# A change to a kernel

A Trainium2 kernel in Tile. Each change is traced through the code before it is run; then its result is given, and at the end why.

## The inputs

From the reference program:

~~~python
D_MODEL = 1024
BATCH = 1
SEQ = 256
DEPTH = 2
CTX_LEN = 256
GRID_W = 64
HEAD_DIM = 64
BRANCH_W = D_MODEL // 2
ATT_HEADS = BRANCH_W // HEAD_DIM
ATT_KV_HEADS = 2
ATT_GROUP = ATT_HEADS // ATT_KV_HEADS
WINDOW = 128
BLOCK = 128
ROPE_BASE = 10000.0
NEG_INF = -1e30
RWKV_HEADS = BRANCH_W // HEAD_DIM
RWKV_W = RWKV_HEADS * HEAD_DIM
W_LORA = 64
A_LORA = 64
G_LORA = 128
DECAY_SCALE = 0.606531
GN_EPS = 64e-5
S5_W = BRANCH_W
S5_GROUP_CH = 16
S5_GROUPS = S5_W // S5_GROUP_CH
S5_STATE = 64
D_FF = 2816
FFN_RES = 0.5
N_BRANCH = 3
N_MOD = 9
ALPHA = (2.0 * DEPTH) ** 0.25
BETA = (8.0 * DEPTH) ** -0.25
LN_EPS = 1e-6
ATT_Q = ATT_HEADS * HEAD_DIM
ATT_KV = ATT_KV_HEADS * HEAD_DIM
ATT_IN = ATT_Q + 2 * ATT_KV
RWKV_IN = 3 * RWKV_W + 2 * W_LORA + A_LORA + G_LORA
N_IN = ATT_IN + RWKV_IN + S5_W + N_BRANCH * D_MODEL
F32 = jnp.float32
kernel_name = 'hybrid_dit_gqa_rwkv7_s5_block'
~~~

The reference program's inputs, by name, type and shape:

~~~text
x: float32 [1, 256, 1024]
c: float32 [1, 1024]
ctx: float32 [1, 256, 1024]
c_ctx: float32 [1024]
w_ada: float32 [2, 1024, 9216]
b_ada: float32 [2, 9216]
ln_g: float32 [2, 3, 1024]
ln_b: float32 [2, 3, 1024]
ffn_w_in: float32 [2, 2, 1024, 5632]
ffn_w_out: float32 [2, 2, 2816, 1024]
w_in: float32 [2, 1024, 6208]
attn_sink: float32 [2, 8]
rwkv_mu: float32 [2, 1856]
rwkv_w0: float32 [2, 2, 512]
rwkv_w2: float32 [2, 2, 64, 512]
rwkv_a0: float32 [2, 512]
rwkv_a2: float32 [2, 64, 512]
rwkv_g2: float32 [2, 128, 512]
rwkv_k_k: float32 [2, 512]
rwkv_k_a: float32 [2, 512]
rwkv_r_k: float32 [2, 8, 64]
rwkv_gn_g: float32 [2, 512]
rwkv_gn_b: float32 [2, 512]
s5_a_re: float32 [2, 2, 32, 64]
s5_a_im: float32 [2, 2, 32, 64]
s5_log_step: float32 [2, 2, 32]
s5_b_re: float32 [2, 32, 64, 16]
s5_b_im: float32 [2, 32, 64, 16]
s5_c_re: float32 [2, 32, 16, 64]
s5_c_im: float32 [2, 32, 16, 64]
s5_d: float32 [2, 512]
s5_glu_w: float32 [2, 512, 512]
s5_glu_b: float32 [2, 512]
branch_proj: float32 [2, 3, 512, 1024]
w_out: float32 [2, 1024, 1024]
~~~

## The kernel

This version passes the check below. Parts that the changes do not touch are left out, as marked.

~~~python
import math
from contextlib import ExitStack, nullcontext
import numpy as np
import concourse.bass as bass
import concourse.tile as tile
from concourse import mybir
from concourse._compat import with_exitstack
F32 = mybir.dt.float32
F32R = mybir.dt.float32r
AF = mybir.ActivationFunctionType
ALU = mybir.AluOpType
PSUM = bass.MemoryType.PSUM
DRAM = bass.MemoryType.DRAM
D = 1024
SEQ = 256
DEPTH = 2
# ... lines 17 to 21 left out
P = 128
HIGH = 3000
class Ctx:
    def __init__(self, ctx, tc):
        self.tc, self.nc = tc, tc.nc
        nc = self.nc
        self.cp = ctx.enter_context(tc.tile_pool(name="consts", bufs=1))
        self.up = ctx.enter_context(tc.tile_pool(name="u", bufs=16))
        self.tp = ctx.enter_context(tc.tile_pool(name="tiny", bufs=2))
        self.dp = ctx.enter_context(tc.tile_pool(name="dram", bufs=1, space=DRAM))
        self.uid = 0
        self.mm = None
    def pools(self, es, name, slots, wbufs, nacc):
        self.ps = es.enter_context(self.tc.tile_pool(name=f"ps_{name}", bufs=3, space=PSUM, reuse_waits="tile"))
        self.nacc = nacc
# ... lines 37 to 42 stand in the diff
        return self.sp.tile([P, 512], F32, name=self.n(base), tag="late", bufs=12)
    def load_x(self, src, after=None):
        nc, xt = self.nc, []
        for i in range(4):
            xt.append([self.late("x") for _ in range(2)])
            if src[i] is not None:
                for h in range(2):
                    nc.sync.dma_start(xt[i][h], src[i][:, h * 512:h * 512 + 512])
        return xt
    def uslot(self, dtype=F32R, base="u"):
        return self.up.tile([P, 512], dtype, name=self.n(base), tag="u")
    def n(self, base):
        self.uid += 1
        return f"{base}_{self.uid}"
# ... lines 57 to 63 stand in the diff
        return self.ps.tile([P, 512], F32, name=self.n("pt"), tag="pt", bufs=8 - self.nacc)
    def raw(self):
        return self.wp.tile([P, 1024], F32, name=self.n("wr"), tag="wr", bufs=self.wb[0])
    def split_w(self, raw, n=1024):
        nc = self.nc
        hi = self.wp.tile([P, 1024], F32R, name=self.n("wh"), tag="wh", bufs=self.wb[1])
        lo = self.wp.tile([P, 1024], F32R, name=self.n("wl"), tag="wl", bufs=self.wb[2])
        nc.scalar.copy(hi[:, :n], raw[:, :n])
        nc.vector.tensor_tensor(lo[:, :n], raw[:, :n], hi.bitcast(F32)[:, :n], ALU.subtract)
# ... lines 73 to 77 left out
        nc.tensor.matmul(ps, wh, xl, start=False, stop=False)
# ... lines 79 to 81 left out
    def rsqrt(self, out, var, eps):
        nc = self.nc
        shape = list(out.shape)
        t = self.tp.tile(shape, F32, name=self.n("rs"), tag="rs")
        e = self.tp.tile(shape, F32, name=self.n("re"), tag="re")
# ... lines 87 to 89 left out
def ada(k, w_ada_l, b_ada_l, cond, groups, dst, rows_dram):
    nc = k.nc
    for chunks in groups:
        ps = k.tmp()
# ... lines 94 to 99 left out
        for kk in range(8):
            ws = []
# ... lines 102 to 110 left out
        rows = k.wp.tile([P, 512], F32, name=k.n("mrow"), tag="mrow", bufs=1)
# ... lines 112 to 114 left out
        pt = k.tmp()
# ... lines 116 to 123 left out
    st = k.tp.tile([P, 2, 6], F32, name=k.n("bs"), tag="bs", bufs=4)
# ... lines 125 to 134 left out
def modulate_T(k, xt, mods, shift, scale, streams=(0, 1)):
# ... lines 136 to 168 left out
    def __init__(self, k, xt, gates, g_row, b_row, res):
        self.k, self.xt, self.gates = k, xt, gates
        self.res = res
        self.g = bcast_rows(k, g_row, "g_bc")
        self.b = bcast_rows(k, b_row, "b_bc")
        self.st = {}
# ... lines 175 to 183 left out
    def finish(self, i):
        k, nc = self.k, self.k.nc
        ag, r = ln_aggr(k, self.st[i])
        for h in range(2):
            x = self.xt[i][h]
            nc.vector.tensor_scalar(x, x, ag[:, 0:1], r, ALU.subtract, ALU.mult)
            nc.vector.tensor_tensor(x, x, self.g[h], ALU.mult)
            nc.vector.tensor_tensor(x, x, self.b[h], ALU.add)
def ffn(k, side, before, mods, mrows, base, w1, w2, g_row, b_row, u, nstream=2):
# ... lines 193 to 198 left out
        pss = []
# ... lines 200 to 209 left out
        sg = k.slot(base="sg")
# ... lines 211 to 223 left out
def down(k, r, hh, hl, w, nstream):
# ... lines 225 to 227 left out
    for half in range(2):
        accs = [k.acc() for _ in range(nt)]
        for f2 in range(nf // 2):
            raw = k.raw()
            nc.sync.dma_start(raw.rearrange("p (f n) -> p f n", f=2), wv[:, 2 * f2:2 * f2 + 2, half * 512:half * 512 + 512])
            wh, wl = k.split_w(raw)
            for i in range(nt):
                tk = slice(i * P, (i + 1) * P)
                for j in range(2):
                    f = 2 * f2 + j
                    sl = slice(j * 512, j * 512 + 512)
                    first, last = f == 0, f == nf - 1
# ... lines 240 to 249 left out
C = 64
NCH = 8
PF = dict(mu=0, w0=15, a0=23, kk=27, ka=31, rk=35, gg=39, gb=43, d=47, gl=51)
NPF = 55
def load_pf(k, l, a):
    nc = k.nc
    rows = k.tp.tile([NPF, P], F32, name=k.n("pfr"), tag="pfr", bufs=1)
# ... lines 257 to 265 left out
    pt = k.tmp()
    nc.tensor.transpose(pt[:, :NPF], rows, k.ident[:NPF, :NPF])
    pf = k.tp.tile([P, NPF + 19], F32, name=k.n("pf"), tag="pf", bufs=2)
# ... lines 269 to 273 left out
def gemm_T(k, u, w, c0, n=128, tok=512):
    nc = k.nc
    uh, ul = u
    wv = w.rearrange("(k p) n -> p k n", p=P)
    out = []
    for c in range(c0, c0 + n, P):
        raw = k.raw()
        nc.sync.dma_start(raw.rearrange("p (k n) -> p k n", k=8), wv[:, :, c:c + P])
        wh, wl = k.split_w(raw)
        ps = k.acc()
        for kk in range(8):
            sl = slice(kk * P, (kk + 1) * P)
            k.mm3(ps[:, :tok], wh[:, sl], wl[:, sl], uh[kk][:, :tok], ul[kk][:, :tok], kk == 0, kk == 7)
        out.append(ps)
# ... lines 288 to 299 stand in the diff
    return o
class Rwkv:
    def __init__(self, k, l, a, u, w_in, pf, ctx_out):
        self.k, self.l, self.a, self.u, self.w, self.pf, self.ctx_out = k, l, a, u, w_in, pf, ctx_out
        nc = k.nc
        self.ns = ns = 1 + ctx_out
        self.tok = tok = 256 * ns
        zw, = gemm_T(k, u, w_in, ATT_IN + 1536, P)
        self.wlo = shift_mix(k, zw, pf, 12, tag=("lo", 3))
        nc.scalar.activation(self.wlo, self.wlo, AF.Tanh)
        za, = gemm_T(k, u, w_in, ATT_IN + 1664, P)
        self.alo = shift_mix(k, za, pf, 13, tag=("lo", 3))
        zg, = gemm_T(k, u, w_in, ATT_IN + 1728, P, tok)
        self.glo = shift_mix(k, zg, pf, 14, ns, tag=("lo", 3))
        nc.scalar.activation(self.glo[:, :tok], self.glo[:, :tok], AF.Sigmoid)
        self.yd = k.dp.tile([512, 512], F32, name=k.n("rwy"), tag=f"rwy{l}")
    def col(self, name, i):
        c = PF[name] + i
        return self.pf[:, c:c + 1]
# ... lines 319 to 337 stand in the diff
        ss = k.tmp()
        nc.tensor.matmul(ss, k.ones_bd, sq, start=True, stop=True)
        nc.scalar.activation(sq, ss, AF.Sqrt, bias=k.eps12)
        nc.vector.reciprocal(sq, sq)
        nc.vector.tensor_tensor(kk, kk, sq, ALU.mult)
        pa = k.tmp()
# ... lines 344 to 350 stand in the diff
        yield
        t = k.s("tm", 3)
        nc.vector.scalar_tensor_tensor(t[:, :tok], r[:, :tok], self.col("rk", p), kx[:, :tok], ALU.mult, ALU.mult)
        pb = k.tmp()
        nc.tensor.matmul(pb[:, :tok], k.ones_bd, t[:, :tok], start=True, stop=True)
        bonus = k.s("bo", 2)
        nc.vector.tensor_tensor(bonus[:, :tok], pb[:, :tok], v[:, :tok], ALU.mult)
        AR, BK = [], []
        pc = k.tp.tile([P, 2, NCH], F32, name=k.n("pc"), tag="pc", bufs=2)
        ch = lambda ap: ap.rearrange("p (n c) -> p n c", c=C)
        for d in range(2):
# ... lines 362 to 374 stand in the diff
            last = cum.rearrange("p (s n c) -> p s n c", s=2, c=C)[:, :, :, C - 1]
            nc.gpsimd.tensor_copy(pc[:, d].rearrange("p (s n) -> p s n", s=2), last if d else last[:, ::-1])
            ar, bk = [None, None], [None, None]
            for st in range(2):
                if d == 0:
                    pos = slice(256, 512) if st == 0 else slice(0, 256)
                    at = pos
                else:
                    pos = slice(0, 256) if st == 0 else slice(256, 512)
                    at = slice(511, 255, -1) if st == 0 else slice(255, None, -1)
# ... lines 385 to 400 left out
    def batch(self, pr):
        k, nc = self.k, self.k.nc
        AR, BK = pr["AR"], pr["BK"]
        G = [[k.sp.tile([P, 8, 128], F32, name=k.n("G"), tag="G", bufs=4) for _ in range(2)] for _ in range(2)]
        Gv = lambda u, h: G[u // 8][h][:, u % 8]
        for st in range(2):
            gw = 128 if st or self.ctx_out else 64
# ... lines 408 to 419 left out
        for st in range(2):
# ... lines 421 to 438 left out
        for X in (X0T, X0):
# ... lines 440 to 447 left out
        for st in range(2):
            for n2 in range(2):
                z = k.s("Z", 4)
                for d in range(2):
                    pv = k.tmp()
                    for j in range(2):
                        n = 2 * n2 + j
                        tok = (0 if st else 4) + (3 - n if d else n)
# ... lines 456 to 460 left out
                    zv = z.rearrange("p (n d h c) -> p n d h c", n=2, d=2, h=2)
                    p4 = pv[:, :256].rearrange("p (n h c) -> p n h c", n=2, h=2)
                    if d:
                        vt = k.sp.tile([P, 256], F32, name=k.n("vt"), tag="vt", bufs=2)
                        nc.scalar.copy(vt.rearrange("p (h n c) -> p n h c", n=2, h=2)[0:64, :, 0], p4[0:64, :, 0])
                        nc.scalar.copy(vt.rearrange("p (h n c) -> p n h c", n=2, h=2)[64:128, :, 1], p4[64:128, :, 1])
                        pv = k.tmp()
# ... lines 468 to 490 left out
        for st in range(2):
# ... lines 492 to 512 left out
            W1 = k.s("X", 4)
            nc.vector.tensor_tensor(u8(W1), u8(ps), mb(k.m32), ALU.mult)
            ps = mm(of(W1), X1T)
            X2 = k.s("X2", 3)
            nc.vector.tensor_tensor(X2, X1T, ps, ALU.subtract)
            X2T.append(X2)
            yield
        pr.update(G=Gv, BT=BT, Z=Z, T=X2T)
# ... lines 521 to 527 stand in the diff
            for n in range(4):
                Z = pr["Z"][2 * st + n // 2].rearrange("p (n d h c) -> p n d h c", n=2, d=2, h=2)[:, n % 2]
                BT = lambda d, h: pr["BT"][st][h][:, (2 * n + d) * C:(2 * n + d) * C + C]
                u0 = 8 * st + 2 * n
                py = k.tmp()
                for d in range(2):
                    for h in range(2):
                        rows, opp = slice(64 * h, 64 * h + 64), slice(64 - 64 * h, 128 - 64 * h)
                        o_ = py[opp, d * C:(d + 1) * C]
# ... lines 537 to 540 left out
                Y = k.sp.tile([P, 128], F32, name=k.n("Y"), tag="Y", bufs=2)
# ... lines 542 to 549 left out
                for h in range(2):
                    rows = slice(64 * h, 64 * h + 64)
                    src = pu[rows, :128].rearrange("p (d c) -> p d c", d=2)
# ... lines 553 to 556 left out
                last = st == 1 and n == 3
# ... lines 558 to 572 left out
                if out:
# ... lines 574 to 582 left out
                    for d in range(2):
                        c = ((3 - n if d else n) + (0 if st else 4)) * C
                        src = po[:, d * C:(d + 1) * C]
                        if d:
                            src = src[:, ::-1]
# ... lines 588 to 593 left out
    def finish(self, pr):
        k, nc, p, n = self.k, self.k.nc, pr["p"], self.tok
        o = pr["o"]
        pm = k.tmp()
        nc.tensor.matmul(pm[:, :n], k.ones_bd, o[:, :n], start=True, stop=True)
        dv = k.s("tm", 3)
        nc.vector.scalar_tensor_tensor(dv[:, :n], pm[:, :n], -1.0 / 64, o[:, :n], ALU.mult, ALU.add)
        nc.scalar.activation(o[:, :n], dv[:, :n], AF.Square)
        pv = k.tmp()
        nc.tensor.matmul(pv[:, :n], k.ones_bd, o[:, :n], start=True, stop=True)
        nc.scalar.activation(o[:, :n], pv[:, :n], AF.Sqrt, bias=k.epsgn, scale=1.0 / 64)
        nc.vector.reciprocal(o[:, :n], o[:, :n])
        nc.vector.tensor_tensor(dv[:, :n], dv[:, :n], o[:, :n], ALU.mult)
        nc.vector.tensor_scalar(dv[:, :n], dv[:, :n], self.col("gg", p), self.col("gb", p), ALU.mult, ALU.add)
        nc.gpsimd.tensor_tensor(dv[:, :n], dv[:, :n], pr["bonus"][:, :n], ALU.add)
        lg = k.sp.tile([P, P], F32, name=k.n("lg"), tag="lg", bufs=2)
        nc.sync.dma_start(lg, self.a["rwkv_g2"][self.l][:, p * P:(p + 1) * P])
        pg = k.tmp()
        nc.tensor.matmul(pg[:, :n], lg, self.glo[:, :n], start=True, stop=True)
        nc.vector.tensor_tensor(dv[:, :n], dv[:, :n], pg[:, :n], ALU.mult)
        nc.sync.dma_start(self.yd[p * P:(p + 1) * P, :n], dv[:, :n])
# ... lines 615 to 624 stand in the diff
            yield from it
# ... lines 626 to 631 stand in the diff
    nc.scalar.copy(hi[:, :n], v[:, :n])
    nc.gpsimd.tensor_tensor(lo[:, :n], v[:, :n], hi.bitcast(F32)[:, :n], ALU.subtract)
    return hi, lo
def rwkv_consts():
    s = np.arange(128)[:, None] % 64
    t = np.arange(64)[None, :]
    gm = np.concatenate([(s < t), (s <= t)], 1)
    m16 = (s // 32 == t // 32) & (s // 16 % 2 == 1) & (t // 16 % 2 == 0)
# ... lines 640 to 645 left out
def setup_consts(k, arr, table):
    nc = k.nc
    n = arr.shape[1]
    t = k.cp.tile([P, n], F32, name="cst", tag="cst")
    nc.sync.dma_start(t, arr)
    off = 0
# ... lines 652 to 679 left out
    V = k.nc.vector
# ... lines 681 to 692 left out
def s5_tables(k, l, a, res):
    nc = k.nc
    tab = k.dp.tile([P, 32, 5, 128], F32, name=k.n("s5tab"), tag=f"s5tab{l}")
    slot = k.late
# ... lines 697 to 699 left out
    are, aim, mag, th, t1, t2, lr, li = (n6[:64, i] for i in range(8))
# ... lines 701 to 707 left out
    V, G = nc.vector, nc.gpsimd
# ... lines 709 to 742 left out
    pt = k.tmp()
# ... lines 744 to 748 left out
    pr, pi = (t[:, :288].rearrange("p (n g) -> p n g", g=32) for t in (pwr, pwi))
# ... lines 750 to 760 left out
    l8 = k.l8[l]
# ... lines 762 to 767 left out
    for x, src in enumerate((pr, pi)):
# ... lines 769 to 778 left out
    for x, src in ((Br, "s5_b_re"), (Bi, "s5_b_im")):
# ... lines 780 to 784 left out
    for src in ("s5_c_re", "s5_c_im"):
# ... lines 786 to 789 left out
        pt = k.tmp()
        for q in range(4):
            nc.tensor.transpose(pt[:, q * 128:q * 128 + 128], c4[:, q], k.ident)
        ct = slot("s5ct")
# ... lines 794 to 800 left out
    for blk in range(16):
        g0 = blk * 2
        gs = slice(g0, g0 + 2)
# ... lines 804 to 820 left out
        for gi in range(2):
# ... lines 822 to 830 left out
        for gi in range(2):
# ... lines 832 to 839 left out
        for gi in range(2):
            nc.scalar.dma_start(ed[g0 + gi], e[32 * gi:32 * gi + 16, :240])
        ws = [half("s5wi") for _ in range(2)]
# ... lines 843 to 850 left out
        pt = k.tmp()
# ... lines 852 to 859 left out
    for t in range(8):
        last = nc.sync.dma_start(tab[16 * t:16 * t + 16, :, 0, :], ed[:, :, (7 - t) * 16:(7 - t) * 16 + 128].rearrange("g c x -> c g x"))
    res.update(tab=tab, last=last)
    yield
class S5:
    def __init__(self, k, l):
        self.k, self.l = k, l
        self.ud = k.dp.tile([8, 512, 64], F32, name=k.n("s5u"), tag="s5u", bufs=1)
        self.yd = k.dp.tile([8, 512, 64], F32, name=k.n("s5y"), tag="s5y", bufs=1)
    def put_u(self, q, ps):
        k, nc = self.k, self.k.nc
# ... lines 871 to 964 stand in the diff
            for i in range(4):
                nc.tensor.matmul(ps[:, :n], gw[i][:, q * P:(q + 1) * P], ge[i][:, :n], start=(i == 0), stop=(i == 3))
            s = k.slot(base="s5sg")
            nc.scalar.activation(s[:, :n], ps[:, :n], AF.Sigmoid, bias=pf[:, PF["gl"] + q:PF["gl"] + q + 1])
            nc.vector.tensor_tensor(s[:, :n], s[:, :n], ge[q][:, :n], ALU.mult)
            out.append(s)
        return out
NEG = -8e30
def att_consts():
    d = np.arange(128)
    R = np.zeros((128, 128), np.float32)
    for m in d:
        if m % 32 < 16:
            R[m + 16, m] = -1.0
        else:
            R[m - 16, m] = 1.0
    n = 16
    inv = (np.float32(10000.0) ** (-np.arange(n, dtype=np.float32) / np.float32(n))).astype(np.float32)
    t = np.arange(SEQ)
    row, col = (t // 64).astype(np.float32), (t % 64).astype(np.float32)
    pos = np.where((d % 64 < 32)[:, None], row[None, :], col[None, :]).astype(np.float32)
    ang = (pos * inv[d % 16][:, None]).astype(np.float32)
# ... lines 987 to 1062 stand in the diff
        with k.tc.high_priority(offset=ahead):
            if next(main, StopIteration) is StopIteration:
                break
        due += ratio
        while due >= 1.0:
            due -= 1.0
# ... lines 1069 to 1075 stand in the diff
    w_in = a["w_in"][l]
# ... lines 1077 to 1121 stand in the diff
            for f2 in range(4):
                raw = k.raw()
                nc.sync.dma_start(raw.rearrange("p (k n) -> p k n", k=4), wv[:, :, f2 * 256:f2 * 256 + 256])
                wh, wl = k.split_w(raw)
                for j in range(2):
                    f = 2 * f2 + j
                    sg = k.slot(base="sg")
                    nc.scalar.dma_start(sg[:, :tok], gd[b * 8 + f, :, :tok])
                    ps = k.acc()
                    for kk in range(4):
                        sl = slice(kk * 256 + j * P, kk * 256 + j * P + P)
                        k.mm3(ps[:, :tok], wh[:, sl], wl[:, sl], parts[kk][0][:, :tok], parts[kk][1][:, :tok], kk == 0, kk == 3)
                    if not done:
                        nc.vector.tensor_tensor(m[f][:, :tok], sg[:, :tok], ps[:, :tok], ALU.mult)
                    else:
# ... lines 1137 to 1152 stand in the diff
        r = Residual(k, xt, gates, a["ln_g"][l, 1], a["ln_b"][l, 1], 1.0)
        down(k, r, [p[0] for p in parts], [p[1] for p in parts], a["w_out"][l], ns)
        u = modulate_T(k, xt, mods, 6, 7, range(ns))
        spill(xt, 2 * ns)
        return u
def full(tc, cst, acst, a, out):
    nc = tc.nc
    with ExitStack() as ctx:
        k = Ctx(ctx, tc)
        setup_consts(k, cst[0], cst[1])
        k.l8 = [k.cp.tile([P, 2, 2, 32], F32, name=f"l8_{i}", tag=f"l8_{i}") for i in range(DEPTH)]
# ... lines 1164 to 1169 left out
        mods = [k.cp.tile([P, 2, 72], F32, name=f"mods{i}", tag=f"mods{i}") for i in range(DEPTH)]
        mrows = [k.dp.tile([2, 9 * D], F32, name=f"mrows{i}", tag=f"mrows{i}") for i in range(DEPTH)]
        xd = k.dp.tile([4, P, D], F32, name="xd", tag="xd")
        k.pf = [None] * DEPTH
        tabs = [None] * DEPTH
# ... lines 1175 to 1182 left out
        def spill(xt, n):
# ... lines 1184 to 1187 left out
        for l in range(DEPTH):
            ctx_out = l < DEPTH - 1
            with ExitStack() as es:
# ... lines 1191 to 1200 left out
                def side(f):
                    next(tg, None)
                    next(ag, None)
                    next(ag, None)
                def before(l=l):
                    for _ in ag:
                        pass
                    for _ in tg:
                        pass
                    tabs[l] = res["tab"]
                    with tc.issue_after(getattr(res["last"], "ins", res["last"])):
                        return k.load_x(xdram if l else xin)
# ... lines 1213 to 1221 stand in the diff
                def side(f):
                    next(ag, None)
                    next(ag, None)
                def before(l=l):
                    for _ in ag:
                        pass
                    return k.load_x(src)
                xt = ffn(k, side, before, mods[l], mrows[l], 6, a["ffn_w_in"][l, 1], a["ffn_w_out"][l, 1], a["ln_g"][l, 2], a["ln_b"][l, 2], u, 1 + ctx_out)
                if ctx_out:
# ... lines 1231 to 1254 left out
        tables.append((put(name, arr), [(n, p.shape[1]) for n, p in parts]))
# ... lines 1256 to 1260 left out
~~~

## The check

Each version is built for the chip and then run in the instruction-level simulator with its race detector on. The run must end, and the outputs must be finite and agree with the reference within bounds. A version can fail by a data race, a semaphore race, a deadlock, NaN or inf, wrong values, a read of memory that it has not written, or a refusal by the build. The simulator fills memory that was never written with NaN and refuses most reads of bytes that still belong to an earlier tile. Tile gives a tile its slot at its first write; tiles of one tag take their slots in the order in which the code first writes them, while other ready work may be reordered; a deadlock over slots is found when the kernel is built.

## Change 1, to the kernel above

~~~diff
--- before.py
+++ after.py
@@ -37,6 +37,8 @@
         self.sp = es.enter_context(self.tc.tile_pool(name=f"s_{name}", bufs=slots, reuse_waits="tile"))
         self.wp = es.enter_context(self.tc.tile_pool(name=f"w_{name}", bufs=2, reuse_waits="tile"))
         self.wb = wbufs
+    def q(self, tag, bufs):
+        return self.qp.tile([P, 512], F32, name=self.n(tag), tag=tag, bufs=bufs)
     def s(self, tag, bufs, dtype=F32):
         return self.sp.tile([P, 512], dtype, name=self.n(tag), tag=tag, bufs=bufs)
     def late(self, base):
@@ -57,7 +59,7 @@
     def slot(self, dtype=F32, base="s"):
         return self.sp.tile([P, 512], dtype, name=self.n(base), tag="s")
     def big(self, n, base):
-        return self.sp.tile([P, n], F32, name=self.n(base), tag=f"{base}", bufs=2)
+        return self.qp.tile([P, n], F32, name=self.n(base), tag=base, bufs=1)
     def acc(self):
         return self.ps.tile([P, 512], F32, name=self.n("acc"), tag="acc", bufs=self.nacc)
     def tmp(self):
@@ -288,12 +290,12 @@
     return out
 def shift_mix(k, ps, pf, row, ns=2, tag=None):
     nc = k.nc
-    zm = k.sp.tile([P, 2, 258], F32, name=k.n("zm"), tag="zm", bufs=2)
+    zm = k.qp.tile([P, 2, 258], F32, name=k.n("zm"), tag="zm", bufs=2)
     nc.gpsimd.memset(zm[:, :, 0:1], 0.0)
     nc.gpsimd.memset(zm[:, :, 257:258], 0.0)
     p2 = ps.rearrange("p (s t) -> p s t", s=2)[:, :ns]
     nc.scalar.activation(zm[:, :ns, 1:257], p2, AF.Copy, scale=pf[:, NPF + row:NPF + row + 1])
-    o = k.s(*tag)
+    o = (k.q if tag[0] == "z" else k.s)(*tag)
     o2 = o.rearrange("p (s t) -> p s t", s=2)[:, :ns]
     nc.vector.scalar_tensor_tensor(o2, p2, pf[:, row:row + 1], zm[:, :ns, 0:256], ALU.mult, ALU.add)
     nc.gpsimd.tensor_tensor(o2, o2, zm[:, :ns, 2:258], ALU.add)
@@ -319,19 +321,19 @@
     def prep(self, p, res):
         k, nc, pf, tok, ns = self.k, self.k.nc, self.pf, self.tok, self.ns
         cs = slice(p * P, (p + 1) * P)
-        lw = k.sp.tile([P, 2, P], F32, name=k.n("lw"), tag="lw", bufs=2)
+        lw = k.qp.tile([P, 2, P], F32, name=k.n("lw"), tag="lw", bufs=2)
         nc.sync.dma_start(lw[:, 0], self.a["rwkv_w2"][self.l].rearrange("d r c -> (d r) c")[:, cs])
         nc.sync.dma_start(lw[:64, 1], self.a["rwkv_a2"][self.l][:, cs])
         zk, = gemm_T(k, self.u, self.w, ATT_IN + 512 + p * P, P)
-        kx = shift_mix(k, zk, pf, 4 + p, tag=("z", 4))
+        kx = shift_mix(k, zk, pf, 4 + p, tag=("z", 2))
         yield
         zr, = gemm_T(k, self.u, self.w, ATT_IN + p * P, P, tok)
-        r = shift_mix(k, zr, pf, p, ns, tag=("z", 4))
+        r = shift_mix(k, zr, pf, p, ns, tag=("z", 2))
         yield
         zv, = gemm_T(k, self.u, self.w, ATT_IN + 1024 + p * P, P)
-        v = shift_mix(k, zv, pf, 8 + p, tag=("z", 4))
+        v = shift_mix(k, zv, pf, 8 + p, tag=("v", 2))
         yield
-        kk = k.s("kk", 2)
+        kk = k.q("kk", 2)
         nc.vector.tensor_scalar(kk, kx, self.col("kk", p), None, ALU.mult)
         sq = k.s("tm", 3)
         nc.scalar.activation(sq, kk, AF.Square)
@@ -344,7 +346,7 @@
         nc.tensor.matmul(pa, lw[:64, 1], self.alo[:64], start=True, stop=True)
         av = k.s("tm", 3)
         nc.scalar.activation(av, pa, AF.Sigmoid, bias=self.col("a0", p))
-        b = k.s("kk", 2)
+        b = k.q("kk", 2)
         nc.gpsimd.tensor_tensor(b, kk, av, ALU.mult)
         nc.vector.tensor_scalar(av, av, self.col("ka", p), pf[:, NPF + 15 + p:NPF + 16 + p], ALU.mult, ALU.add)
         nc.vector.tensor_tensor(kx, kx, av, ALU.mult)
@@ -362,13 +364,13 @@
             pw = k.tmp()
             hs = slice(64 * d, 64 * d + 64)
             nc.tensor.matmul(pw, lw[hs, 0], self.wlo[hs], start=True, stop=True)
-            sg = k.s("dc", 4)
+            sg = k.q("dc", 4)
             nc.scalar.activation(sg, pw, AF.Sigmoid, bias=self.col("w0", 4 * d + p))
-            cum = k.s("dc", 4)
+            cum = k.q("dc", 4)
             rev = slice(None, None, -1) if d else slice(None)
             nc.vector.tensor_tensor_scan(cum, k.scanmask, sg[:, rev], 0.0, ALU.mult, ALU.add)
             nc.gpsimd.tensor_tensor(sg[:, rev], cum, sg[:, rev], ALU.subtract)
-            pex, pin = k.s("dc", 4), k.s("dc", 4)
+            pex, pin = k.q("dc", 4), k.q("dc", 4)
             nc.scalar.activation(pex, sg[:, rev], AF.Exp, scale=-DECAY)
             nc.scalar.activation(pin, cum, AF.Exp, scale=DECAY)
             nc.scalar.activation(cum, cum, AF.Exp, scale=-DECAY)
@@ -521,7 +523,7 @@
     def chain(self, pr):
         k, nc = self.k, self.k.nc
         AR, G = pr["AR"], pr["G"]
-        o = pr["o"] = k.s("o", 2)
+        o = pr["o"] = k.s("o", 1)
         S = None
         for st in range(2):
             out = st == 1 or self.ctx_out
@@ -615,10 +617,10 @@
     def run(self):
         pr = {}
         yield from self.prep(0, pr)
-        for p in range(4):
+        for p in range(3):
             yield from self.batch(pr)
             nxt = {}
-            it = self.prep(p + 1, nxt) if p < 3 else iter(())
+            it = self.prep(p + 1, nxt)
             for _ in self.chain(pr):
                 next(it, None)
                 yield
@@ -626,6 +628,12 @@
             self.finish(pr)
             yield
             pr = nxt
+        self.pr = pr
+    def last(self):
+        yield from self.batch(self.pr)
+        yield from self.chain(self.pr)
+        self.finish(self.pr)
+        yield
 def split_slot(k, v, n=512):
     nc = k.nc
     hi, lo = k.uslot(), k.uslot()
@@ -871,94 +879,98 @@
         s = k.s("st", 3)
         nc.scalar.copy(s.rearrange("p (t j) -> p t j", t=8), ps.rearrange("p (j t) -> p t j", t=8))
         nc.sync.dma_start(self.ud[:, q * 128:q * 128 + 128, :].rearrange("t p j -> p t j"), s.rearrange("p (t j) -> p t j", t=8))
-    def states(self, tab):
+    def drive(self, tab):
         k, nc = self.k, self.k.nc
         U = k.big(2048, "s5U")
-        u3 = U.rearrange("p (g j) -> p g j", j=64)
+        self.u3 = u3 = U.rearrange("p (g j) -> p g j", j=64)
         for t in range(8):
             (nc.sync if t % 2 else nc.scalar).dma_start(
                 u3[16 * t:16 * t + 16], self.ud[t].rearrange("(g c) j -> c g j", c=16))
-        X = k.big(4096, "s5X")
-        x4 = X.rearrange("p (x g j) -> p x g j", x=2, j=64)
+        self.X = k.big(4096, "s5X")
+        self.x4 = self.X.rearrange("p (x g j) -> p x g j", x=2, j=64)
         for blk in range(4):
-            w = [k.slot(base="s5w") for _ in range(4)]
-            pss = []
+            gs = slice(blk * 8, blk * 8 + 8)
             for x in range(2):
+                w = k.raw()
+                nc.sync.dma_start(w.rearrange("p (g c) -> p g c", g=8), tab[:, gs, 1 + x, :])
                 ps = k.tmp()
-                pss.append(ps)
-            for hb in range(2):
-                gs = slice(blk * 8 + hb * 4, blk * 8 + hb * 4 + 4)
-                for x in range(2):
-                    nc.sync.dma_start(w[hb * 2 + x].rearrange("p (g c) -> p g c", g=4), tab[:, gs, 1 + x, :])
-                for gi in range(4):
-                    g = blk * 8 + hb * 4 + gi
-                    col = (hb * 4 + gi) * 64
+                for gi in range(8):
+                    g = blk * 8 + gi
                     fw = u3[:, g].rearrange("p (s j) -> p s j", s=2)[:, ::-1, :]
                     bw = u3[:, g, ::-1]
-                    for x in range(2):
-                        wx = w[hb * 2 + x][:, gi * 128:gi * 128 + 128]
-                        nc.tensor.matmul(pss[x][0:64, col:col + 64].rearrange("p (s j) -> p s j", s=2), wx[:, 0:64], fw, start=True, stop=True)
-                        nc.tensor.matmul(pss[x][64:128, col:col + 64], wx[:, 64:128], bw, start=True, stop=True)
-            for x in range(2):
-                nc.scalar.copy(x4[:, x, blk * 8:blk * 8 + 8, :], pss[x].rearrange("p (g j) -> p g j", j=64))
+                    wx, col = w[:, gi * 128:gi * 128 + 128], gi * 64
+                    nc.tensor.matmul(ps[0:64, col:col + 64].rearrange("p (s j) -> p s j", s=2), wx[:, 0:64], fw, start=True, stop=True)
+                    nc.tensor.matmul(ps[64:128, col:col + 64], wx[:, 64:128], bw, start=True, stop=True)
+                nc.scalar.copy(self.x4[:, x, gs, :], ps.rearrange("p (g j) -> p g j", j=64))
+                yield
+    def states(self):
+        k, V, x4 = self.k, self.k.nc.vector, self.x4
         l8 = k.l8[self.l]
         for i in range(1, 64):
-            t = k.wp.tile([P, 2, 2, 32], F32, name=k.n("s5st"), tag="s5st", bufs=2)
-            G = nc.vector
-            G.tensor_tensor(t[:, 0], x4[:, :, :, i - 1], l8[:, 0], ALU.mult)
-            G.tensor_tensor(t[:, 1], x4[:, ::-1, :, i - 1], l8[:, 1], ALU.mult)
-            G.tensor_tensor(x4[:, :, :, i], x4[:, :, :, i], t[:, 0], ALU.add)
-            G.tensor_tensor(x4[:, :, :, i], x4[:, :, :, i], t[:, 1], ALU.add)
-        N = k.big(4096, "s5X")
-        n4 = N.rearrange("p (x g j) -> p x g j", x=2, j=64)
+            t = k.s("st", 3)[:, :128].rearrange("p (o x g) -> p o x g", o=2, x=2)
+            V.tensor_tensor(t[:, 0], x4[:, :, :, i - 1], l8[:, 0], ALU.mult)
+            V.tensor_tensor(t[:, 1], x4[:, ::-1, :, i - 1], l8[:, 1], ALU.mult)
+            V.tensor_tensor(x4[:, :, :, i], x4[:, :, :, i], t[:, 0], ALU.add)
+            V.tensor_tensor(x4[:, :, :, i], x4[:, :, :, i], t[:, 1], ALU.add)
+            yield
+        self.n4 = []
         f, b = slice(0, 64), slice(64, 128)
-        nc.scalar.copy(n4[f, :, :, 0:32], x4[f, :, :, 31:63])
-        nc.scalar.copy(n4[f, :, :, 33:64], x4[f, :, :, 0:31])
-        nc.vector.memset(n4[f, :, :, 32:33], 0.0)
-        nc.vector.tensor_copy(n4[b, :, :, 0:63], x4[b, :, :, 62::-1])
-        nc.vector.memset(n4[b, :, :, 63:64], 0.0)
-        self.u3, self.n4 = u3, n4
-    def output(self, tab, a, pf, ctx_out):
-        k, nc, l = self.k, self.k.nc, self.l
-        u3, n4 = self.u3, self.n4
-        Y = k.big(2048, "s5U")
-        y3 = Y.rearrange("p (g j) -> p g j", j=64)
+        for blk in range(4):
+            tag = "wh" if blk < 2 else "wl"
+            n4 = k.wp.tile([P, 1024], F32, name=k.n("s5N"), tag=tag, bufs=k.wb[1 + blk // 2]).rearrange("p (x g j) -> p x g j", x=2, j=64)
+            x = x4[:, :, blk * 8:blk * 8 + 8]
+            k.nc.scalar.copy(n4[f, :, :, 0:32], x[f, :, :, 31:63])
+            k.nc.scalar.copy(n4[f, :, :, 33:64], x[f, :, :, 0:31])
+            k.nc.gpsimd.memset(n4[f, :, :, 32:33], 0.0)
+            k.nc.gpsimd.tensor_copy(n4[b, :, :, 0:63], x[b, :, :, 62::-1])
+            k.nc.gpsimd.memset(n4[b, :, :, 63:64], 0.0)
+            self.n4.append(n4)
+        yield
+    def read(self, tab):
+        k, nc = self.k, self.k.nc
+        Y = self.X[:, :2048]
         for blk in range(4):
             ps = k.tmp()
-            for hb in range(2):
-                gs = slice(blk * 8 + hb * 4, blk * 8 + hb * 4 + 4)
-                w = [k.slot(base="s5w") for _ in range(3)]
-                for x, i in ((0, 0), (1, 3), (2, 4)):
-                    nc.sync.dma_start(w[x].rearrange("p (g c) -> p g c", g=4), tab[:, gs, i, :])
-                for gi in range(4):
-                    g = blk * 8 + hb * 4 + gi
-                    o = ps[:, (hb * 4 + gi) * 64:(hb * 4 + gi) * 64 + 64]
-                    ws = [t[:, gi * 128:gi * 128 + 128] for t in w]
-                    nc.tensor.matmul(o, ws[0], u3[:, g], start=True, stop=False)
-                    nc.tensor.matmul(o, ws[1], n4[:, 0, g], start=False, stop=False)
-                    nc.tensor.matmul(o, ws[2], n4[:, 1, g], start=False, stop=True)
-            nc.vector.tensor_copy(Y[:, blk * 512:blk * 512 + 512], ps)
+            for gi in range(8):
+                if gi % 4 == 0:
+                    w = []
+                    for i in (0, 3, 4):
+                        w.append(k.uslot(F32, "s5w"))
+                        nc.sync.dma_start(w[-1].rearrange("p (g c) -> p g c", g=4), tab[:, blk * 8 + gi:blk * 8 + gi + 4, i, :])
+                o = ps[:, gi * 64:gi * 64 + 64]
+                ws = [t[:, gi % 4 * 128:gi % 4 * 128 + 128] for t in w]
+                nc.tensor.matmul(o, ws[0], self.u3[:, blk * 8 + gi], start=True, stop=False)
+                nc.tensor.matmul(o, ws[1], self.n4[blk][:, 0, gi], start=False, stop=False)
+                nc.tensor.matmul(o, ws[2], self.n4[blk][:, 1, gi], start=False, stop=True)
+            nc.scalar.copy(Y[:, blk * 512:blk * 512 + 512], ps)
+            yield
+        y3 = Y.rearrange("p (g j) -> p g j", j=64)
         for t in range(8):
             (nc.sync if t % 2 else nc.scalar).dma_start(
                 self.yd[t].rearrange("(g c) j -> c g j", c=16), y3[16 * t:16 * t + 16])
-        gw = []
-        for q in range(4):
-            t = k.slot(base="s5gw")
-            nc.scalar.dma_start(t, a["s5_glu_w"][l][q * P:(q + 1) * P])
-            gw.append(t)
+        yield
+    def gelu(self, pf):
+        k, nc = self.k, self.k.nc
         ge = []
         for q in range(4):
             yq, uq = k.slot(base="s5yq"), k.slot(base="s5uq")
             qs = slice(q * 128, q * 128 + 128)
             t3 = lambda x: x.rearrange("p (t j) -> p t j", t=8)
+            nc.sync.dma_start(t3(uq), self.ud[:, qs].rearrange("t p j -> p t j"))
             nc.sync.dma_start(t3(yq), self.yd[:, qs].rearrange("t p j -> p t j"))
-            nc.sync.dma_start(t3(uq), self.ud[:, qs].rearrange("t p j -> p t j"))
             d = pf[:, PF["d"] + q:PF["d"] + q + 1]
             nc.vector.scalar_tensor_tensor(yq, uq, d, yq, ALU.mult, ALU.add)
             g = k.slot(base="s5g")
             nc.scalar.activation(g.rearrange("p (j t) -> p t j", t=8), t3(yq), AF.Gelu_apprx_tanh)
             ge.append(g)
-        n = 512 if ctx_out else 256
+        return ge
+    def glu(self, a, pf, ge, n):
+        k, nc, l = self.k, self.k.nc, self.l
+        gw = []
+        for q in range(4):
+            t = k.slot(base="s5gw")
+            nc.sync.dma_start(t, a["s5_glu_w"][l][q * P:(q + 1) * P])
+            gw.append(t)
         out = []
         for q in range(4):
             ps = k.tmp()
@@ -987,76 +999,91 @@
     q, kk = np.arange(128)[:, None], np.arange(128)[None, :]
     m0 = np.where(kk + 128 - q <= 128, 0.0, NEG)
     m1 = np.where(q + 128 - kk <= 128, 0.0, NEG)
-    return [("rot", R), ("cos", np.cos(ang)), ("sin", np.sin(ang)), ("am0", m0), ("am1", m1)]
+    return [("cos", np.cos(ang)), ("sin", np.sin(ang)), ("rot", R), ("am0", m0), ("am1", m1)]
 class Attention:
-    def __init__(self, k, l, a, zd, cst, ctx_out):
-        nc = k.nc
-        self.k, self.ctx_out = k, ctx_out
-        self.nsk = k.tp.tile([P, 8], F32, name=k.n("nsk"), tag="nsk")
-        nc.scalar.dma_start(self.nsk, a["attn_sink"][l].rearrange("(o h) -> o h", o=1).broadcast_to([P, 8]))
-        self.sk = k.tp.tile([P, 8], F32, name=k.n("sk"), tag="sk")
-        nc.vector.tensor_copy(self.sk, self.nsk)
-        nc.vector.tensor_scalar(self.nsk, self.nsk, -1.0, None, ALU.mult)
-        self.z = []
-        for i in range(6):
-            t = k.slot(base="attz")
-            n = 256 if (i < 4 and not ctx_out) else 512
-            nc.sync.dma_start(t[:, :n], zd[i * P:(i + 1) * P, :n])
-            self.z.append(t)
-        for i in range(5):
-            q = self.z[i][:, :256]
-            pr = k.tmp()
-            nc.tensor.matmul(pr[:, :256], cst["rot"], q, start=True, stop=True)
-            t = k.slot(base="rope")
-            nc.vector.tensor_tensor(t[:, :256], pr[:, :256], cst["sin"], ALU.mult)
-            nc.gpsimd.tensor_tensor(q, q, cst["cos"], ALU.mult)
-            nc.gpsimd.tensor_tensor(q, q, t[:, :256], ALU.add)
-        self.ks = k.slot(base="ks")
-        nc.sync.dma_start(self.ks[0:64], self.z[4][64:128])
-        nc.sync.dma_start(self.ks[64:128], self.z[4][0:64])
+    def __init__(self, k, l, a, zd, acst, ctx_out):
+        self.k, self.l, self.a, self.zd, self.acst, self.ctx_out = k, l, a, zd, acst, ctx_out
+        self.yd = k.dp.tile([512, 512], F32, name=k.n("atty"), tag=f"atty{l}")
+    def load(self, i, n=512):
+        t = self.k.uslot(F32, "attz")
+        self.k.nc.sync.dma_start(t[:, :n], self.zd[i * P:(i + 1) * P, :n])
+        return t
+    def rope(self, t):
+        k, nc, cst = self.k, self.k.nc, self.cst
+        q = t[:, :256]
+        pr = k.tmp()
+        nc.tensor.matmul(pr[:, :256], cst["rot"], q, start=True, stop=True)
+        s = k.uslot(F32, "rope")
+        nc.vector.tensor_tensor(s[:, :256], pr[:, :256], cst["sin"], ALU.mult)
+        nc.gpsimd.tensor_tensor(q, q, cst["cos"], ALU.mult)
+        nc.gpsimd.tensor_tensor(q, q, s[:, :256], ALU.add)
+    def run(self):
+        k, nc, ctx_out, l, a = self.k, self.k.nc, self.ctx_out, self.l, self.a
+        self.cst = cst = {}
+        ct = [k.uslot(F32, "attc") for _ in range(2)]
+        for c, t in ((0, ct[0]), (512, ct[1])):
+            w = min(512, self.acst[0].shape[1] - c)
+            nc.scalar.dma_start(t[:, :w], self.acst[0][:, c:c + w])
+        off = 0
+        for name, w in self.acst[1]:
+            cst[name] = ct[off // 512][:, off % 512:off % 512 + w]
+            off += w
+        key, vz = self.load(4), self.load(5)
+        nsk = k.tp.tile([P, 8], F32, name=k.n("nsk"), tag="nsk")
+        nc.scalar.dma_start(nsk, a["attn_sink"][l].rearrange("(o h) -> o h", o=1).broadcast_to([P, 8]))
+        sk = k.tp.tile([P, 8], F32, name=k.n("sk"), tag="sk")
+        nc.vector.tensor_copy(sk, nsk)
+        nc.vector.tensor_scalar(nsk, nsk, -1.0, None, ALU.mult)
+        self.rope(key)
+        ks = k.uslot(F32, "ks")
+        nc.sync.dma_start(ks[0:64], key[64:128])
+        nc.sync.dma_start(ks[64:128], key[0:64])
         pv = k.tmp()
         for b in range(4):
-            nc.tensor.transpose(pv[:, b * P:(b + 1) * P], self.z[5][:, b * P:(b + 1) * P], k.ident)
-        self.v = k.slot(base="vt")
-        nc.scalar.copy(self.v, pv)
-        self.am = (cst["am0"], cst["am1"])
-    def pair(self, p):
-        k, nc = self.k, self.k.nc
-        nq = 4 if self.ctx_out else 2
-        kv = p // 2
-        py = k.acc()
-        for h in range(2):
-            rows = slice(64 * h, 64 * h + 64)
-            head = 2 * p + h
-            key = self.z[4] if kv == h else self.ks
-            for qt in range(nq):
-                k0, nk = (0, 512) if qt < 2 else (256, 256)
-                ps = k.tmp()
-                nc.tensor.matmul(ps[:, :nk], self.z[p][rows, qt * P:(qt + 1) * P], key[rows, k0:k0 + nk], start=True, stop=True)
-                if qt < 2:
-                    c = slice(128, 256) if qt == 0 else slice(0, 128)
-                    nc.vector.tensor_tensor(ps[:, c], ps[:, c], self.am[qt], ALU.add)
-                st = k.tp.tile([P, 4], F32, name=k.n("ast"), tag="ast", bufs=4)
-                nc.vector.reduce_max(st[:, 0:1], ps[:, :nk], mybir.AxisListType.X)
-                nc.vector.tensor_scalar(st[:, 1:2], st[:, 0:1], -0.125, self.nsk[:, head:head + 1], ALU.mult, ALU.min)
-                pt = k.slot(base="ap")
-                nc.scalar.activation(pt[:, :nk], ps[:, :nk], AF.Exp, bias=st[:, 1:2], scale=0.125, accum_out=st[:, 2:3])
-                nc.scalar.activation(st[:, 3:4], self.sk[:, head:head + 1], AF.Exp, bias=st[:, 1:2])
-                nc.vector.tensor_tensor(st[:, 2:3], st[:, 2:3], st[:, 3:4], ALU.add)
-                nc.vector.reciprocal(st[:, 2:3], st[:, 2:3])
-                nc.vector.tensor_scalar(pt[:, :nk], pt[:, :nk], st[:, 2:3], None, ALU.mult)
-                pT = k.tmp()
-                nb = nk // P
-                for b in range(nb):
-                    nc.tensor.transpose(pT[:, b * P:(b + 1) * P], pt[:, b * P:(b + 1) * P], k.ident)
-                tT = k.slot(base="apT")
-                nc.scalar.copy(tT[:, :nk], pT[:, :nk])
-                for b in range(nb):
-                    nc.tensor.matmul(py[rows, qt * P:(qt + 1) * P], self.v[:, (k0 // P + b) * P + 64 * kv:(k0 // P + b) * P + 64 * kv + 64],
-                                     tT[:, b * P:(b + 1) * P], start=(b == 0), stop=(b == nb - 1))
-        y = k.slot(base="ay")
-        nc.vector.tensor_copy(y[:, :nq * P], py[:, :nq * P])
-        return y
+            nc.tensor.transpose(pv[:, b * P:(b + 1) * P], vz[:, b * P:(b + 1) * P], k.ident)
+        v = k.uslot(F32, "vt")
+        nc.scalar.copy(v, pv)
+        yield
+        nq = 4 if ctx_out else 2
+        for p in range(4):
+            q = self.load(p, nq * P)
+            self.rope(q)
+            kv = p // 2
+            py = k.acc()
+            for h in range(2):
+                rows = slice(64 * h, 64 * h + 64)
+                head = 2 * p + h
+                kt = key if kv == h else ks
+                for qt in range(nq):
+                    k0, nk = (0, 512) if qt < 2 else (256, 256)
+                    ps = k.tmp()
+                    nc.tensor.matmul(ps[:, :nk], q[rows, qt * P:(qt + 1) * P], kt[rows, k0:k0 + nk], start=True, stop=True)
+                    if qt < 2:
+                        c = slice(128, 256) if qt == 0 else slice(0, 128)
+                        nc.vector.tensor_tensor(ps[:, c], ps[:, c], cst[f"am{qt}"], ALU.add)
+                    st = k.tp.tile([P, 4], F32, name=k.n("ast"), tag="ast", bufs=4)
+                    nc.vector.reduce_max(st[:, 0:1], ps[:, :nk], mybir.AxisListType.X)
+                    nc.vector.tensor_scalar(st[:, 1:2], st[:, 0:1], -0.125, nsk[:, head:head + 1], ALU.mult, ALU.min)
+                    pt = k.uslot(F32, "ap")
+                    nc.scalar.activation(pt[:, :nk], ps[:, :nk], AF.Exp, bias=st[:, 1:2], scale=0.125, accum_out=st[:, 2:3])
+                    nc.scalar.activation(st[:, 3:4], sk[:, head:head + 1], AF.Exp, bias=st[:, 1:2])
+                    nc.vector.tensor_tensor(st[:, 2:3], st[:, 2:3], st[:, 3:4], ALU.add)
+                    nc.vector.reciprocal(st[:, 2:3], st[:, 2:3])
+                    nc.vector.tensor_scalar(pt[:, :nk], pt[:, :nk], st[:, 2:3], None, ALU.mult)
+                    pT = k.tmp()
+                    nb = nk // P
+                    for b in range(nb):
+                        nc.tensor.transpose(pT[:, b * P:(b + 1) * P], pt[:, b * P:(b + 1) * P], k.ident)
+                    tT = k.uslot(F32, "apT")
+                    nc.scalar.copy(tT[:, :nk], pT[:, :nk])
+                    for b in range(nb):
+                        nc.tensor.matmul(py[rows, qt * P:(qt + 1) * P], v[:, (k0 // P + b) * P + 64 * kv:(k0 // P + b) * P + 64 * kv + 64],
+                                         tT[:, b * P:(b + 1) * P], start=(b == 0), stop=(b == nb - 1))
+                    yield
+            y = k.uslot(F32, "ay")
+            nc.vector.tensor_copy(y[:, :nq * P], py[:, :nq * P])
+            nc.sync.dma_start(self.yd[p * P:(p + 1) * P, :nq * P], y[:, :nq * P])
+            yield
 def weave(k, main, filler, ratio, ahead=HIGH):
     due = 0.0
     while True:
@@ -1069,7 +1096,7 @@
             next(filler, None)
     for _ in filler:
         pass
-def mixer(k, l, a, u, ctx_out):
+def mixer(k, l, a, u, acst, tab, ctx_out):
     nc, tc = k.nc, k.tc
     ns = 1 + ctx_out
     tok = 256 * ns
@@ -1077,45 +1104,60 @@
     zd = k.dp.tile([768, 512], F32, name=k.n("zatt"), tag=f"zatt{l}")
     gd = k.dp.tile([24, P, 512], F32, name=k.n("gates"), tag=f"gates{l}")
     s5 = S5(k, l)
+    att = Attention(k, l, a, zd, acst, ctx_out)
     pf = k.pf[l]
+    def rest():
+        for i in range(6):
+            n = tok if i < 4 else 512
+            ps, = gemm_T(k, u, w_in, i * P, P, n)
+            t = k.s("st", 3)
+            nc.vector.tensor_copy(t[:, :n], ps[:, :n])
+            nc.sync.dma_start(zd[i * P:(i + 1) * P, :n], t[:, :n])
+            yield
+        for q in range(4):
+            ps, = gemm_T(k, u, w_in, 2624 + q * P)
+            s5.put_u(q, ps)
+            yield
+        for i in range(24):
+            ps, = gemm_T(k, u, w_in, 3136 + i * P, P, tok)
+            t = k.s("st", 3)
+            nc.scalar.activation(t[:, :tok], ps[:, :tok], AF.Sigmoid)
+            nc.sync.dma_start(gd[i, :, :tok], t[:, :tok])
+            yield
+    def branches():
+        yield from s5.drive(tab)
+        st = s5.states()
+        for _ in att.run():
+            next(st, None)
+            next(st, None)
+            yield
+        yield from st
+        yield from s5.read(tab)
     with ExitStack() as es:
         k.pools(es, f"mixa{l}", 1, (2, 2, 2), 2)
-        def rest():
-            for i in range(6):
-                n = tok if i < 4 else 512
-                ps, = gemm_T(k, u, w_in, i * P, P, n)
-                t = k.s("st", 3)
-                nc.vector.tensor_copy(t[:, :n], ps[:, :n])
-                nc.sync.dma_start(zd[i * P:(i + 1) * P, :n], t[:, :n])
-                yield
-            for q in range(4):
-                ps, = gemm_T(k, u, w_in, 2624 + q * P)
-                s5.put_u(q, ps)
-                yield
-            for i in range(24):
-                ps, = gemm_T(k, u, w_in, 3136 + i * P, P, tok)
-                t = k.s("st", 3)
-                nc.scalar.activation(t[:, :tok], ps[:, :tok], AF.Sigmoid)
-                nc.sync.dma_start(gd[i, :, :tok], t[:, :tok])
-                yield
-        rw = Rwkv(k, l, a, u, w_in, pf, ctx_out)
-        weave(k, rw.run(), rest(), 0.5)
-    return rw, s5, zd, gd
-def merge(k, l, a, src, mods, mrows, acst, tab, rw, s5, zd, gd, ctx_out, spill):
+        with tc.tile_pool(name=f"prep{l}", bufs=1, reuse_waits="tile") as k.qp:
+            rw = Rwkv(k, l, a, u, w_in, pf, ctx_out)
+            weave(k, rw.run(), rest(), W1)
+        with tc.tile_pool(name=f"s5p{l}", bufs=1, reuse_waits="tile") as k.qp:
+            weave(k, rw.last(), branches(), W2)
+    return rw, s5, att, gd
+W1, W2 = 0.55, 6.0
+def merge(k, l, a, src, mods, mrows, rw, s5, att, gd, ctx_out, spill):
     nc = k.nc
     ns = 1 + ctx_out
     tok = 256 * ns
     pf = k.pf[l]
     with ExitStack() as es:
-        k.pools(es, f"mixb{l}", 29, (2, 2, 2), 4)
-        cst, off = {}, 0
-        ct = k.sp.tile([P, acst[0].shape[1]], F32, name=k.n("attc"), tag="attc", bufs=1)
-        nc.sync.dma_start(ct, acst[0])
-        for name, w in acst[1]:
-            cst[name] = ct[:, off:off + w]
-            off += w
+        k.pools(es, f"mixb{l}", 40, (2, 2, 2), 4)
         m = [k.slot(base="m") for _ in range(8)]
         done = []
+        def load(yd):
+            out = []
+            for p in range(4):
+                t = k.slot(base="y")
+                nc.sync.dma_start(t[:, :tok], yd[p * P:(p + 1) * P, :tok])
+                out.append(t)
+            return out
         def branch(b, y):
             parts = [split_slot(k, t, tok) for t in y]
             wv = a["branch_proj"][l, b].rearrange("(k p) n -> p k n", p=P)
@@ -1137,16 +1179,12 @@
                         nc.vector.tensor_tensor(sg[:, :tok], sg[:, :tok], ps[:, :tok], ALU.mult)
                         nc.gpsimd.tensor_tensor(m[f][:, :tok], m[f][:, :tok], sg[:, :tok], ALU.add)
             done.append(b)
-        s5.states(tab)
-        att = Attention(k, l, a, zd, cst, ctx_out)
-        branch(0, [att.pair(p) for p in range(4)])
-        ry = []
-        for p in range(4):
-            t = k.slot(base="ry")
-            nc.sync.dma_start(t[:, :tok], rw.yd[p * P:(p + 1) * P, :tok])
-            ry.append(t)
-        branch(1, ry)
-        branch(2, s5.output(tab, a, pf, ctx_out))
+        ya = load(att.yd)
+        ge = s5.gelu(pf)
+        branch(0, ya)
+        yr = load(rw.yd)
+        branch(2, s5.glu(a, pf, ge, tok))
+        branch(1, yr)
         parts = [split_slot(k, t, tok) for t in m]
         gates = [bcast_rows(k, mrows[s, 5 * D:6 * D], "gate") for s in range(ns)]
         xt = k.load_x(src)
@@ -1213,9 +1251,9 @@
                 xt = ffn(k, side, before, mods[l], mrows[l], 0, a["ffn_w_in"][l, 0], a["ffn_w_out"][l, 0], a["ln_g"][l, 0], a["ln_b"][l, 0], u, 2)
                 u = modulate_T(k, xt, mods[l], 3, 4)
                 spill(xt, 4 if ctx_out else 2)
-            mid = mixer(k, l, a, u, ctx_out)
+            mid = mixer(k, l, a, u, acst, tabs[l], ctx_out)
             src = [xdram[i] if i < 2 or ctx_out else None for i in range(4)]
-            u = merge(k, l, a, src, mods[l], mrows[l], acst, tabs[l], *mid, ctx_out, spill)
+            u = merge(k, l, a, src, mods[l], mrows[l], *mid, ctx_out, spill)
             with ExitStack() as es:
                 k.pools(es, f"ffb{l}", 46, FB, 5)
                 ag = ada_all(1, [A_, B_, C_, D_, E_]) if l == 0 else iter(())
~~~

### Trace

1. Hunks in order.
- `q()` added: tiles from `k.qp`. `big` moves to `qp` with bufs=1.
- `shift_mix`: `zm` to `qp`; tag "z" goes to `k.q`, any other tag to `k.s`.
- `prep`: `lw`, "kk", "dc" to `qp`; "z" 4 to 2; `v` gets tag "v", 2.
- `chain`: "o" 2 to 1.
- `run` stops after pair 2; `last` does pair 3.
- S5: `drive`/`states`/`read`/`gelu`/`glu`; weights in "wr" and "u" slots, `n4` in "wh"/"wl", `Y` over `X`.
- Attention becomes a generator on "u" slots with a DRAM `yd`; constants reordered.
- `mixer`: two weaves, pools `prep{l}` and `s5p{l}`. `merge`: 40 slots, branch order 0, 2, 1. `full`: new arguments.

2. Does pair 3 read a tile of the closed `prep` pool? `self.pr` comes from `prep(3)`, drained by `yield from it` in the first weave; `batch` and `chain` of it run under `s5p`. `v` is the value that must outlive prep. Its tag is "v", and `(k.q if tag[0] == "z" else k.s)` sends it to `sp`. The "lo" tiles also go to `sp`; `bonus` is `k.s("bo", 2)`, `pc` is in `tp`. What stays in `qp`: `kx`, `r`, `kk`, `b`, the "dc" four, `lw`, `zm`. These feed the AR/BK construction. Lines 385 to 400, which finish that and fill `res`, are left out; the printed consumers name AR, BK, G, Z, BT, bonus, o and p. Nothing printed reads a `qp` tile after the pool closes.

3. Do the smaller counts lock? "z" 2: `kx` and `r` are the two per prep, and the next prep starts only after this one is drained. "kk" 2: `kk`, `b`. "dc" 4: `sg`, `cum`, `pex`, `pin` for d=0, and the same four for d=1 after them. "v" 2: pair p is read in `batch`, pair p+1 written during `chain(p)`. "o" 1: `finish(p)` makes the last read of `o`, and `chain(p+1)` writes the next after it in code order. None holds a slot that its own release needs.

4. Space in `mixa`, per partition. Old: z 8192, zm 2×2080=4160, lw 2048, kk 4096, dc 8192, o 4096; sum 30784. New `sp` part: v 4096, o 2048. `prep`: zm 4160 + z 4096 + lw 2048 + kk 4096 + dc 8192 = 22592. `s5p`: 8192 + 16384 = 24576. Larger phase: 6144 + 24576 = 30720, 64 bytes under the old sum. The states scratch reuses "st". `mixb`: 11 slots add 22528, while two s5U (16384), two s5X (32768), `attc` (3584) and s5st (1024) go. Both shrink.

5. Are the 16 "u" slots free in phase two? Their readers are `gemm_T` calls in `Rwkv.__init__`, `prep` and `rest`. `weave` ends with `for _ in filler: pass`, so all are written before `last`. Attention then keeps ct[0], ct[1], key, ks, v (5), plus vz early, plus q, rope, ap, apT, ay in turn: about 11. Slots come from the free pool, so the long-lived five do not block a later tile. `read` takes three per half block, after attention has ended.

6. Constants: width 256+256+128+128+128=896. c=0 loads 512, c=512 loads 384. cos is at ct[0] 0, sin at ct[0] 256, rot at ct[1] 0, am0 at 128, am1 at 256. No entry crosses 512, because the list was reordered to match.

7. `drive`: `w` is [128,1024] viewed as 8×128, and `tab[:, gs, 1 + x, :]` is 8×128. Block 0 fills cols 0..511 of `ps`; gi=7 ends at 512, one bank. Each output is a single matmul with start and stop on rows 0-63 or 64-127; the PSUM page of the Trainium skill says that a `first_mm` clears bits, not data, so finished columns keep their sums. The copy writes x4[:, x, gs]; block 3 ends at group 32. `ud` was written by `put_u` in `rest`, earlier in code; `tabs[l]` was set in `before`.

8. `states`: `t` is 128 columns as 2×2×32, against [P,2,32] slices; i runs 1 to 63. Attention yields 1+4×9=37 times with nq=4, so 74 steps finish the generator; with nq=2 it is 21, 42 steps, and `yield from st` does the remainder. All of `n4` is made before `read`. Coverage: forward 0..31, 32, 33..63; backward 0..62, 63. GpSimd handles only SBUF here, and reversed reads already occur on it (`last[:, ::-1]`).

9. Do four live `n4` collide with weights? Blocks 0,1 use "wh", 2,3 "wl", two slots each, 1024 fp32 as for split weights. `last`, attention, `drive` and `read` call no `split_w`, so no other tile asks for them until `merge` opens its own pool. `raw` uses "wr".

10. `Y = self.X[:, :2048]` overwrites x4. Could a copy land before the `n4` reads? Both are accesses of the same tile, and the reads come first in code, so Tile orders the WAR. `read` accumulates three matmuls per 64 columns, each group complete before the next start; the dependence on one PSUM tile keeps that order.

11. Banks: 2 "acc" + 6 "pt". `py` lives across filler yields on "acc", which `last` does not print any use of. `drive`, `read` and each attention step release their "pt" without crossing a yield, so in code order they keep no "pt" slot across a step of main.

12. Attention data: `load(p, nq * P)` fills exactly the columns that `qt` reads. `rope(key)` precedes the two `ks` DMAs. `v` is transposed from `vz`. `att.yd` gets :tok columns and `merge` loads :tok. The mask add has one PSUM and one SBUF input, legal on VectorE.

13. `merge`: with `done` empty, branch 0 writes `m[f]`; 2 and 1 add. `wv` and `gd` index by b, so order does not change the sum. Peak slots: m 8, ge 4, yr 4, gw 4, out 4 and some `sg`, about 26 of 40. `ge` comes from `ud` and `yd`, both fully written. The five-value unpacking into `merge` matches.

14. Forecast: no step reached a fault. The riskiest accesses are pair 3's reads after `prep{l}` closes, closed by the tag test that keeps `v` in `sp`; next is the tight space, closed by the sum of 30720 against 30784. The remaining doubt is in the omitted lines of `prep` and `batch`.

Verdict before the run: it passes the check (chance of passing: 85 in 100).

### Result

The version passed the check.

## Why change 1 passed

A near version deadlocked:

~~~text
DeadlockException: Deadlock detected!
Tile re_2412_11989 (needed by I-11991, InstMemset from kernel.py::90) is waiting for a slot of tag 're' of pool 'tiny' (bufs=2); all of that tag's slots are held by re_2402_11953, re_2407_11971.
Tile wr_2119_10587 (needed by I-10588, InstDMACopy from kernel.py::937) is waiting for a slot of tag 'wr' of pool 'w_mixa0' (bufs=2); all of that tag's slots are held by wr_2117_10583, wr_2118_10585.
If the tiles on a line above must be live at the same time, raise bufs= for their tag or give some of them another tag.
  line 1295, in kernel: with _tile.TileContext(nc) as tc:
~~~

From that version to this one:

~~~diff
--- before.py
+++ after.py
@@ -931,13 +931,13 @@
         Y = self.X[:, :2048]
         for blk in range(4):
-            gs = slice(blk * 8, blk * 8 + 8)
-            w = []
-            for i in (0, 3, 4):
-                w.append(k.raw())
-                nc.sync.dma_start(w[-1].rearrange("p (g c) -> p g c", g=8), tab[:, gs, i, :])
             ps = k.tmp()
             for gi in range(8):
+                if gi % 4 == 0:
+                    w = []
+                    for i in (0, 3, 4):
+                        w.append(k.uslot(F32, "s5w"))
+                        nc.sync.dma_start(w[-1].rearrange("p (g c) -> p g c", g=4), tab[:, blk * 8 + gi:blk * 8 + gi + 4, i, :])
                 o = ps[:, gi * 64:gi * 64 + 64]
-                ws = [t[:, gi * 128:gi * 128 + 128] for t in w]
+                ws = [t[:, gi % 4 * 128:gi % 4 * 128 + 128] for t in w]
                 nc.tensor.matmul(o, ws[0], self.u3[:, blk * 8 + gi], start=True, stop=False)
                 nc.tensor.matmul(o, ws[1], self.n4[blk][:, 0, gi], start=False, stop=False)
~~~

The place that could most easily break is `read`, where three weight tiles are live together: `ws[0]`, `ws[1]` and `ws[2]` feed the three matmuls into `o`, and the same tiles are read again for the next `gi`, behind the matmul that reads `ws[2]`. The tag "wr" has two slots here, from `k.pools(es, f"mixa{l}", 1, (2, 2, 2), 2)` and `bufs=self.wb[0]`.

The near version took all three from `k.raw()`. Its message shows the result: wr_2119 waits for a slot of tag 'wr' of pool 'w_mixa0' (bufs=2), both held by wr_2117 and wr_2118. Those two are released only after matmuls that come after the third tile's first write, so the wait cannot end. The message's other line, tag 're' in 'tiny', concerns another pool; it likely follows from the same stall, though the message does not say how.

The passing version takes them with `k.uslot(F32, "s5w")`, from a pool opened with bufs=16, and reloads at `gi % 4 == 0`. Each tile is 512 columns, so four groups of 128 fit, and `ws` indexes `gi % 4 * 128`. Three live tiles of 16 leave room once attention's generator is exhausted. `drive` still uses `k.raw()`, but one tile per matmul group, which two slots serve.

The deciding rule, that a tile waits until a slot of its tag is released, comes from the message and the code.

On a chip. No chip run of this version is shown, and a pass in the simulator leaves that open.

The trace in hindsight. The forecast was right. Step 5 decided it, noting that `read` takes "three per half block" from the 16 "u" slots after attention has ended; step 9 put `raw` on "wr" without counting how many are live at once, which for `drive` is one tile per group. Step 11 holds in the printed code: `drive`, `read` and each attention step make their last use of a "pt" tile before the yield. Step 13 is false in "five-value unpacking": `mixer` returns four values, `rw, s5, att, gd`, and `merge` takes those four, so the match itself holds. Step 2 rests on left-out lines 385 to 400, and step 14 on the left-out lines of `prep` and `batch`; the result settles that nothing there breaks the check, and that the 30720 against 30784 bytes of step 4 fit.

To carry over. When a loop's weight tiles move to another tag, count how many one accumulation needs live at once and compare that with the tag's `bufs` in the pool then open.
